# A change to a kernel

A Trainium2 kernel in raw Bass. Each change is traced through the code before it is run; then its result is given, and at the end why.

## The inputs

From the reference program:

~~~python
D_MODEL = 2048
BATCH = 1
SEQ = 512
DEPTH = 1
DEC_BATCH = 8
DEC_SEQ = 1
PAST_LEN = 4096
PAGE_SIZE = 128
GROUP_WIDTH = D_MODEL // 4
SSD_WIDTH = GROUP_WIDTH
SSD_HEAD_DIM = 64
SSD_HEADS = SSD_WIDTH // SSD_HEAD_DIM
SSD_GROUPS = 2
SSD_STATE = 64
SSD_CONV = 4
SSD_CHUNK = 128
XBC_WIDTH = SSD_WIDTH + 2 * SSD_GROUPS * SSD_STATE
S5_WIDTH = GROUP_WIDTH
S5_CH = 16
S5_GROUPS = S5_WIDTH // S5_CH
S5_STATE = 64
SC_WIDTH = GROUP_WIDTH
SC_CONV = 3
POOL_WIDTH = GROUP_WIDTH
POOL_WINDOWS = (2, 4, 8, 16)
POOL_GROUP = POOL_WIDTH // len(POOL_WINDOWS)
POOL_HIST = max(POOL_WINDOWS) - 1
N_MEM = 256
XA_HEADS = 4
XA_HEAD_DIM = D_MODEL // XA_HEADS
D_FF = 4 * D_MODEL
EPS = 1e-6
IN_SPLIT_SIZES = (SSD_WIDTH, XBC_WIDTH, SSD_HEADS, S5_WIDTH, SC_WIDTH, SC_WIDTH, SC_WIDTH, POOL_WIDTH)
IN_WIDTH = sum(IN_SPLIT_SIZES)
kernel_name = 'hymba_ssd_s5_conv_pool_step'
~~~

The reference program's inputs, by name, type and shape:

~~~text
x_prompt: float32 [1, 512, 2048]
x_sample: float32 [8, 1, 2048]
mem_prompt: float32 [1, 256, 2048]
state_ssd_conv: float32 [1, 8, 3, 768]
state_ssd: float32 [1, 8, 8, 64, 64]
state_s5_re: float32 [1, 8, 32, 64]
state_s5_im: float32 [1, 8, 32, 64]
state_sconv: float32 [1, 8, 2, 512]
state_pool: float32 [1, 8, 15, 512]
cache_mem_k: float32 [1, 8, 256, 4, 512]
cache_mem_v: float32 [1, 8, 256, 4, 512]
norm_mix_g: float32 [1, 2048]
w_in: float32 [1, 2048, 3848]
ssd_conv_w: float32 [1, 4, 768]
ssd_conv_b: float32 [1, 768]
ssd_dt_bias: float32 [1, 8]
ssd_a_log: float32 [1, 8]
ssd_d: float32 [1, 8]
s5_lam_re: float32 [1, 32, 64]
s5_lam_im: float32 [1, 32, 64]
s5_log_dt: float32 [1, 32]
s5_b_re: float32 [1, 32, 64, 16]
s5_b_im: float32 [1, 32, 64, 16]
s5_c_re: float32 [1, 32, 16, 64]
s5_c_im: float32 [1, 32, 16, 64]
s5_d: float32 [1, 512]
s5_w_glu: float32 [1, 512, 512]
s5_b_glu: float32 [1, 512]
sc_conv_w: float32 [1, 3, 512]
pool_w: float32 [1, 4, 128, 128]
pool_scale: float32 [1, 512]
mix_out_g: float32 [1, 2048]
w_out: float32 [1, 2048, 2048]
norm_xa_g: float32 [1, 2048]
norm_mem_g: float32 [1, 2048]
w_q: float32 [1, 2048, 2048]
w_k: float32 [1, 2048, 2048]
w_v: float32 [1, 2048, 2048]
w_o: float32 [1, 2048, 2048]
norm_mlp_g: float32 [1, 2048]
w_up: float32 [1, 2048, 8192]
w_down: float32 [1, 8192, 2048]
final_norm_g: float32 [2048]
~~~

## The kernel

This version passes the check below. Parts that the changes do not touch are left out, as marked.

~~~python
from contextlib import ExitStack
import numpy as np
import concourse.bass as bass
from concourse import mybir
from concourse.alu_op_type import AluOpType as ALU
F32 = mybir.dt.float32
F32R = mybir.dt.float32r
ACT = mybir.ActivationFunctionType
AX = mybir.AxisListType
P = 128
D = 2048
KT = D // P
SEQ = 512
NS = 8
TOK = SEQ + NS
# ... lines 16 to 19 left out
DFF = 4 * D
EPS = 1e-6
# ... lines 22 to 30 left out
PH = 15
C_Z, C_XBC, C_DT, C_U5, C_B, C_C, C_HV, C_POOL = 0, 512, 1280, 1288, 1800, 2312, 2824, 3336
IN_W = 3848
T_KV, T_OUT, T_Q, T_O, T_MLP = 15, 31, 39, 47, 55
N_CHUNK = DFF // D
T_END = T_MLP + 16 * N_CHUNK
O_KV, O_OUT, O_Q, O_O, O_MLP = 30, 38, 54, 70, 86
# ... lines 38 to 70 left out
class Steps:
    def __init__(self, eng, own):
        self.eng, self.own, self.n, self.loop_i, self.per = eng, own, {}, [], {}
    def __call__(self, ins, sem=None):
        sem = sem or self.own
# ... lines 76 to 81 left out
    def enter(self, i, per):
        self.loop_i.append((i, {s: c for s, c in per}))
# ... lines 84 to 89 left out
def build(nc, io, consts_ap, outs):
# ... lines 91 to 101 left out
    R_A = R_H + KT * TOK * 4
# ... lines 103 to 108 left out
    def small(name, shape, dt=F32):
        n = 4
        for s in shape[1:]:
            n *= s
        t = at(name, shape, here["at"], dt)
        here["at"] += (n + 31) // 32 * 32
        assert here["at"] <= 229344, here["at"]
        return t
    ctx = ExitStack()
    with ctx:
        def sem(name):
            return ctx.enter_context(nc.semaphore(name))
# ... lines 121 to 141 left out
        mnat = at("mnat", [P, 2, D], R_B + 32768)
        msq = at("msq", [P, D], R_B + 24576)
# ... lines 144 to 146 left out
        s5nat = at("s5nat", [NS, 2, D], R_H)
# ... lines 148 to 157 left out
        sm = at("sm", [P, 24, NST], R_B + 12288)
# ... lines 159 to 174 left out
        BU = R_B + 32768
# ... lines 176 to 192 left out
        ht = at("ht", [P, 32, 64], R_A + 58368)
# ... lines 194 to 201 left out
        selG = at("selG", [8, 4, P], BU + 23296)
# ... lines 203 to 222 left out
        ynat = at("ynat", [P, 5, D], R_A)
        idn = small("idn", [P, P])
        ones = small("ones", [P, P])
        causal = small("causal", [P, P])
        mks = small("mks", [P, 112])
        gains = small("gains", [P, 6, KT])
        cvw = small("cvw", [P, 6, 4])
        cvb = small("cvb", [P, 6])
        scw = small("scw", [P, 4, 3])
        c4 = small("c4", [P, 4, 4])
        dtb = small("dtb", [NH, 4])
        rB = small("rB", [P, TOK])
        ssq = small("ssq", [P, TOK])
        sqt = small("sqt", [P, TOK])
        upr = at("upr", [P, TOK], here["at"])
        dtr = small("dtr", [NH, TOK])
        dwt = small("dwt", [P, KT, NH])
        dwh = small("dwh", [P, KT, NH], F32R)
        dwl = small("dwl", [P, KT, NH], F32R)
        convS = small("convS", [P, 6, 24])
        scS = small("scS", [P, 4, 16])
        plS = small("plS", [P, 4, NS])
        h0 = small("h0", [P, 2, NST, NS])
        sde = small("sde", [NH, 8])
        scn = small("scn", [P, 4, 10])
        cvt = small("cvt", [P, 6, 11])
        plt = small("plt", [P, 4, 23])
        s5o = small("s5o", [P, 2, NS + 1, NST])
        rmem = small("rmem", [P, 8])
        s5p = small("s5p", [P, 8, NST])
        smx = small("smx", [P, 16])
        hsq = at("hsq", [P, TOK], here["at"])
        xrow = at("xrow", [40, 384], here["at"])
        yrow = at("yrow", [NS, GW], here["at"])
        pr = small("pr", [P, NMEM])
# ... lines 258 to 263 stand in the diff
        s.cst_in = sem("cst_in")
        s.gain_in = sem("gain_in")
        s.row_tr = sem("row_tr")
        s.pair_ev = sem("pair_ev")
        s.par_ev = sem("par_ev")
        s.par_in = sem("par_in")
# ... lines 270 to 282 left out
        s.tile_free = sem("tile_free")
# ... lines 284 to 288 left out
        s.ss_done = sem("ss_done")
        s.stat_mm = sem("stat_mm")
        s.inv_done = sem("inv_done")
        s.r_ready = sem("r_ready")
# ... lines 293 to 321 left out
        s.glu_in = sem("glu_in")
# ... lines 323 to 329 left out
        s.pl_ev = sem("pl_ev")
        s.cv_in0 = sem("cv_in0")
        s.sc_in0 = sem("sc_in0")
        s.sc_in1 = sem("sc_in1")
        s.pu0 = sem("pu0")
# ... lines 335 to 341 stand in the diff
        s.cv_act = sem("cv_act")
        s.dt_ask = sem("dt_ask")
        s.dt_act = sem("dt_act")
        s.dt_done = sem("dt_done")
        s.tm_tr = sem("tm_tr")
# ... lines 347 to 407 left out
        s.so_tr = sem("so_tr")
        s.so_ev = sem("so_ev")
        s.up_sq = sem("up_sq")
        s.hid_hi = sem("hid_hi")
        s.hid_lo = sem("hid_lo")
# ... lines 413 to 418 stand in the diff
        s.pool_own = sem("pool_own")
        raw_rdy = (s.raw0, s.raw1)
        x_in = (s.x_in0, s.x_in1, s.x_in2, s.x_in3)
        pj = (s.pj0, s.pj1)
        kv_out = (s.kv0, s.kv1)
# ... lines 424 to 432 left out
        def lin_tile(b):
            return lin[:, 2 * b:2 * b + 2, 0:HALF]
        def kp(w):
            return w.rearrange("(k p) n -> p k n", p=P)
        def mm_n(f, e):
            return 1 + 5 * f + e
        def dv_n(f, e):
# ... lines 440 to 447 stand in the diff
        block = ctx.enter_context(nc.Block())
        @block.sync
        def _(sp):
            def load_tokens(c):
                sp.dma_start(xnat[:, 0:4, 512 * c:512 * c + 512],
                             io["x_prompt"].rearrange("(t p) n -> p t n", p=P)[:, :, 512 * c:512 * c + 512]).then_inc(x_in[c], 16)
            load_tokens(0)
            sp.dma_start(xnat[0:NS, 4, :], io["x_sample"]).then_inc(x_in[0], 16)
            def load_first(pos):
                if pos >= 2:
                    sp.wait_ge(s.w_hi, pos - 1)
                    sp.wait_ge(s.w_lo, pos - 1)
                slot = FIRST[pos]
                sp.dma_start(raw[:, pos % 2, :].rearrange("p (k n) -> p k n", n=P),
                             kp(io["w_in"])[:, 8 * (slot % 2):8 * (slot % 2) + 8,
                                            C_U5 + P * (slot // 2):C_U5 + P * (slot // 2) + P]).then_inc(raw_rdy[pos % 2], 16)
            def load(T, slot, src, shape):
                sp.wait_ge(s.w_hi, 4 * T + (slot - 1))
                sp.wait_ge(s.w_lo, 4 * T + (slot - 1))
                dst = raw[:, slot % 2, :].rearrange("p (k n) -> p k n", n=shape)
                sp.dma_start(dst, src).then_inc(raw_rdy[slot % 2], 16)
            def load_pair(T, w, col, k0=0, turned=0):
                load_slots(T, w, col, range(4), k0, turned)
            def load_slots(T, w, col, slots, k0=0, turned=0):
                for slot in slots:
                    load(T, slot, kp(w)[:, bass.ds(k0 + 8 * ((slot + turned) % 2), 8), bass.ds(col + P * (slot // 2), P)], P)
            def dma(out, in_, sm):
                sp.dma_start(out, in_).then_inc(sm, 16)
# ... lines 476 to 482 left out
            dma(ones[:], consts_ap[:, 128:256], s.cst2_in)
            dma(causal[:], consts_ap[:, 256:384], s.cst2_in)
            dma(mks[:], consts_ap[:, 384:496], s.cst2_in)
# ... lines 486 to 488 left out
            with sp.Fori(1, 10) as p:
                load_pair(p, io["w_in"], 256 * p + C_U5)
            with sp.Fori(0, 3) as p:
                load_pair(p + 10, io["w_in"], 256 * p)
            sp.wait_ge(s.s5_y, 4)
            for i in range(2):
                sp.dma_start(mnat[:, i, :], io["mem"][P * i:P * i + P, :]).then_inc(s.mem_in, 16)
            with sp.Fori(3, 5) as p:
                load_pair(p + 10, io["w_in"], 256 * p)
            for m, w in enumerate(("w_v", "w_k")):
                with sp.Fori(0, 4) as b:
                    for u in range(8):
                        load(2 * b + (T_KV + 8 * m + u // 4), u % 4,
                             kp(io[w])[:, 2 * u:2 * u + 2, bass.ds(512 * b, 512)], 512)
            for p in range(8):
                load_pair(p + T_OUT, io["w_out"], 256 * p, 0, 1)
            def load_piece(hd, i):
                n = 16 * hd + i
                kv, b = i // NS, i % NS
                if n >= 4:
                    j = n - 4
                    if (j % 16) < NS:
                        sp.wait_ge(s.ss_ev, NS * (j // 16) + j % 16 + 1)
                    else:
                        sp.wait_ge(s.spv, NS * (j // 16) + j % 16 - NS + 1)
                else:
                    sp.wait_ge(s.split_lo, 32 + 16)
                src = io["cache_k" if kv == 0 else "cache_v"][b].rearrange("(m p) n -> p m n", p=P)
                sp.dma_start(piece[:, n % 4, :, :], src[:, :, XAD * hd:XAD * hd + XAD]).then_inc(pc_in[n % 4], 16)
# ... lines 518 to 520 left out
            for hd in range(XAH):
                for i in range(4):
                    load_piece(hd, i)
                if hd < XAH - 1:
                    T, w, c0 = T_Q + 2 * hd + 3, io["w_q"], 512 * hd + 768
                    load_slots(T, w, c0, (0, 1))
                    load_piece(hd, 4)
                    load_piece(hd, 5)
                    load_slots(T, w, c0, (2,))
                    load_piece(hd, 6)
                    load_piece(hd, 7)
                    load_slots(T, w, c0, (3,))
# ... lines 533 to 542 left out
                    load_piece(hd, i)
            with sp.Fori(1, 8) as p:
                load_pair(p + T_O, io["w_o"], 256 * p)
            with sp.Fori(0, N_CHUNK) as c:
                with sp.Fori(0, 8) as p:
                    load_pair(16 * c + p + T_MLP, io["w_up"], 2048 * c + 256 * p)
# ... lines 549 to 555 stand in the diff
            sp.wait_ge(s.out_st, 16 * N_OUT)
        @block.gpsimd
        def _(pool):
            step = Steps(pool, s.pool_own)
            def lo_unit(T, slot):
                pool.wait_ge(s.w_hi, 4 * T + slot + 1)
# ... lines 562 to 570 left out
            step(pool.memset(ssq[:], 0.0))
            lo_first(0)
            lo_first(1)
            for k in range(KT):
                pool.wait_ge(s.sq_done, k + 1)
                step(pool.tensor_tensor(ssq[:], ssq[:], sqt[:], ALU.add), s.ss_done)
# ... lines 577 to 600 left out
        def _(act):
            step = Steps(act, s.act_own)
            def hi_units(first, last, T0=T_KV):
                for g in range(first, last):
# ... lines 605 to 607 left out
                    act.activation(whi[:, slot, :], raw[:, slot % 2, :], ACT.Copy).then_inc(s.w_hi, 1)
            def hi_first(pos):
                act.wait_ge(raw_rdy[pos % 2], 16 * (pos // 2 + 1))
                act.activation(whi[:, FIRST[pos], :], raw[:, pos % 2, :], ACT.Copy).then_inc(s.w_hi, 1)
            def hi_turn(T):
                hi_slots(T, range(4))
            def hi_slots(T, slots):
                for slot in slots:
                    act.wait_ge(raw_rdy[slot % 2], 32 * T + 16 * (slot // 2 + 1))
                    act.wait_ge(s.pe_unit, 4 * T + (slot - 3))
                    act.activation(whi[:, slot, :], raw[:, slot % 2, :], ACT.Copy).then_inc(s.w_hi, 1)
            def dma(out, in_, sm):
                act.dma_start(out, in_).then_inc(sm, 16)
            dma(idn[:], consts_ap[:, 0:128], s.cst_in)
            for i, g in enumerate(("norm_mix_g", "mix_out_g", "norm_xa_g", "norm_mem_g", "norm_mlp_g", "final_norm_g")):
# ... lines 623 to 627 left out
            for i, g in enumerate(("s5_lam_re", "s5_lam_im")):
# ... lines 629 to 632 left out
            for i, g in enumerate(("s5_d", "s5_b_glu", "pool_scale")):
                rows(94 + 4 * i, 4, io[g].rearrange("(k p) -> k p", p=P))
            def split_tile(n, k, src, g):
                act.activation(mov[n // KT][:, k, :], src, ACT.Copy, scale=gains[:, g, k:k + 1]).then_inc(s.split_hi, 1)
                if n >= 1:
                    act.wait_ge(s.ss_done, n)
# ... lines 639 to 641 left out
            step(act.activation(gains[:].rearrange("p a b -> p (a b)"), lin[:, 0, 0:96], ACT.Copy))
            def parameters():
                act.wait_ge(s.row_tr, 2)
                t = lin[:, 2, 0:106]
                for out, src in ((s5p[:, 5, :], t[:, 0:16]), (c4[:, 0, :], t[:, 16:20]),
# ... lines 647 to 651 left out
                    act.activation(out, src, ACT.Copy).then_inc(s.par_ev, 1)
            parameters()
            for k in range(KT):
                for pos in ((0, 1), (2,), (3,))[k] if k < 3 else ():
                    hi_first(pos)
                if k == 12:
                    act.wait_ge(s.cst2_in, 96)
                    act.activation(dwh[:], dwt[:], ACT.Copy).then_inc(s.dt_hi, 1)
# ... lines 660 to 663 left out
            def root(n):
                act.wait_ge(s.inv_done, n + 1)
                act.activation(rB[:], rB[:], ACT.Sqrt).then_inc(s.r_ready, 1)
            hi_slots(1, (0,))
            root(0)
# ... lines 669 to 675 left out
            def turn_u(f):
                act.wait_ge(s.tile_free, f + 1)
# ... lines 678 to 692 left out
            act.wait_ge(s.ss_done, KT)
# ... lines 694 to 703 left out
            for i in range(3):
                act.activation(sm[:, 10 + i, :], sm[:, 0, :], ACT.Exp, scale=float(2 << i)).then_inc(s.s5_act, 1)
            act.wait_ge(s.s5_ask, 3)
            act.activation(ang[:, 1, :, :], ang[:, 0, :, :], ACT.Sin).then_inc(s.s5_act, 1)
            act.activation(ang[:, 2, :, :], ang[:, 0, :, :], ACT.Sin, scale=0.5).then_inc(s.s5_act, 1)
# ... lines 709 to 718 left out
            def s5_weights(f):
                act.wait_ge(s.s5_mm, mm_n(f, 1))
                for c in range(2):
                    act.activation(etw[:, c, :, :].rearrange("p a b -> p (a b)"), aux[:, c, :], ACT.Copy).then_inc(s.s5_ac, 1)
                act.wait_ge(s.s5_mm, mm_n(f, 2))
                act.wait_ge(s.fp_st, 16 * (f + 1))
                act.activation(fw[:], aux[:, 2, 0:P], ACT.Copy).then_inc(s.s5_ac, 1)
# ... lines 726 to 731 left out
            def s5_rows_out(f):
                if f >= 1:
                    act.wait_ge(s.ys_st, 144 * f)
                for i in range(2):
                    act.wait_ge(s.s5_mm, mm_n(f, 4 + i))
                    act.activation(yc[:, i:8:2, :], aux[:, 2 + i, 0:4 * NY].rearrange("p (a b) -> p a b", a=4),
                                   ACT.Copy).then_inc(s.s5_ac, 1)
# ... lines 739 to 752 left out
            def mem_rows(g):
                for k in range(4 * g, 4 * g + 4):
                    act.wait_ge(s.mem_tr, k + 1)
                    act.activation(memh[:, k, :], aux[:, k % 4, 0:NMEM], ACT.Copy,
                                   scale=gains[:, 3, k:k + 1]).then_inc(s.mem_hi, 1)
            def store_tile(t):
                act.wait_ge(s.tile_free, t + 1)
                src = stg[:, t % 2, :] if t >= 6 else (sqt[:], ssq[:])[t % 2]
                dma(uscr[in_row(t):in_row(t) + P, :], src, pj[t % 2])
            def hi_s5(T):
                for slot in range(4):
# ... lines 764 to 775 left out
                    if n == 51:
# ... lines 777 to 779 left out
                        act.activation(rmem[:, 2:4], rmem[:, 2:4], ACT.Sqrt).then_inc(s.mem_r, 1)
            def kv_store(b):
                act.wait_ge(s.tile_free, O_KV + b + 1)
# ... lines 783 to 799 left out
            def load_short(i):
                for j, c0 in enumerate((C_C, C_HV, C_B)):
                    o = 2 if j == 0 else 0
                    dma(scb[:, i % 2, j, o:o + TOK], uscr[c0 + P * i:c0 + P * i + P, :], sc_in[i % 2])
# ... lines 804 to 808 left out
                load_conv(i)
            load_short(0)
            load_short(1)
            hi_units(4, 6)
            act.wait_ge(s.s5_y, 4)
            for i in range(4):
# ... lines 815 to 821 stand in the diff
                               bias=dtw[:, 3, CH * c + CH - 1:CH * c + CH]).then_inc(s.dt_act, 1)
            act.activation(sde[:, 0:8], sde[:, 0:8], ACT.Exp).then_inc(s.dt_act, 1)
            dma(plw[:], io["pool_w"].rearrange("g c d -> c g d"), s.pl_in)
            load_pool(0)
            load_pool(1)
# ... lines 827 to 829 left out
            act.activation(cvt[:], xb[:, :, SEQ:SEQ + 11], ACT.Copy).then_inc(s.tails, 1)
# ... lines 831 to 839 left out
            for j, rows in enumerate((sde[:, 0:8], dtw[:, 2, SEQ:TOK])):
# ... lines 841 to 880 left out
            def pool_tail(i):
                act.activation(plt[:, i, :], pu[:, i % 2, SEQ:PH + TOK], ACT.Copy).then_inc(s.tails, 1)
# ... lines 883 to 899 left out
            def norm_squares(j, ready, count):
                act.wait_ge(ready, count)
                for i in range(4):
                    act.wait_ge(s.ss_done, KT + 4 * j + max(i - 1, 0))
# ... lines 904 to 906 left out
            root(1)
# ... lines 908 to 910 left out
            root(2)
# ... lines 912 to 914 left out
            root(3)
# ... lines 916 to 948 left out
            def mix_hi(k):
                act.activation(mixh[:, k, :], y[:, k, :], ACT.Copy).then_inc(s.split_hi, 1)
# ... lines 951 to 953 left out
            root(4)
# ... lines 955 to 974 left out
            for j, n in enumerate(("re", "im")):
# ... lines 976 to 986 left out
            def residual_pair(m, n, t, mo, g):
                for i in range(2):
                    act.wait_ge(s.tile_free, t + (i + 1))
                    act.wait_ge(s.ss_done, n + i)
                    src = flat(h)[:, bass.ds(TOK * (m + i), TOK)]
                    act.activation(flat(mo)[:, bass.ds(TOK * (m + i), TOK)], src, ACT.Copy,
                                   scale=gains[:, g, bass.ds(m + i, 1)]).then_inc(s.split_hi, 1)
                    act.activation(sqt[:], src, ACT.Square).then_inc(s.sq_done, 1)
            with act.Fori(0, 8) as p:
                hi_turn(p + (T_OUT + 1))
                residual_pair(2 * p, 2 * p + 2 * KT, 2 * p + O_OUT, ah, 2)
# ... lines 998 to 1001 left out
            root(5)
# ... lines 1003 to 1006 left out
            def o_hi(first, last):
                for k in range(first, last):
                    act.activation(oh[:, k, :], q[:, k, :], ACT.Copy).then_inc(s.oh_hi, 1)
            for hd in range(XAH):
# ... lines 1011 to 1014 left out
                for tt in range(4):
# ... lines 1016 to 1019 left out
                    act.activation(pr[:], aux[:, 2, 0:NMEM], ACT.Exp, scale=SCALE,
# ... lines 1021 to 1029 left out
                act.activation(prs[:], aux[0:NS, 2, 0:NMEM], ACT.Exp, scale=SCALE, bias=smx[0:NS, 5:6],
# ... lines 1031 to 1037 left out
            with act.Fori(0, 8) as p:
                hi_turn(p + (T_O + 1))
                residual_pair(2 * p, 2 * p + 3 * KT, 2 * p + O_O, mh, 4)
            root(6)
            def up_pair(c, p):
                hi_turn(16 * c + p + (T_MLP + 1))
                for i in range(2):
                    act.wait_ge(s.tile_free, 32 * c + 2 * p + (O_MLP + i + 1))
                    step(act.activation(hsq[:], upr[:], ACT.Square), s.up_sq)
                    act.activation(fh[:, bass.ds(2 * p + i, 1), :], hsq[:], ACT.Copy).then_inc(s.hid_hi, 1)
            with act.Fori(0, N_CHUNK - 1) as c:
                step.enter(c, [(s.up_sq, 16)])
                with act.Fori(0, 8) as p:
                    step.enter(p, [(s.up_sq, 2)])
                    up_pair(c, p)
                step.leave(8)
                with act.Fori(0, 8) as p:
                    hi_turn(16 * c + p + (T_MLP + 9))
            step.leave(N_CHUNK - 1)
            with act.Fori(0, 8) as p:
                step.enter(p, [(s.up_sq, 2)])
                up_pair(N_CHUNK - 1, p)
            step.leave(8)
            L = 16 * (N_CHUNK - 1)
            def last_pair(p):
                for i in range(2):
                    act.wait_ge(s.tile_free, 2 * p + (O_MLP + 32 * (N_CHUNK - 1) + 16 + i + 1))
                    act.wait_ge(s.ss_done, 2 * p + (4 * KT + i))
                    act.activation(sqt[:], flat(h)[:, bass.ds(TOK * (2 * p + i), TOK)], ACT.Square).then_inc(s.sq_done, 1)
            with act.Fori(0, 7) as p:
# ... lines 1068 to 1081 stand in the diff
            def out_unit(T, i, half, t, hi, lo, ready, order):
                if half == 0 and not (isinstance(t, int) and t < 2):
                    pe.wait_ge(s.tile_free, t - 1)
                slot = 2 * i + half
                pe.wait_ge(s.w_lo, 4 * T + slot + 1)
                for n in range(8 * half, 8 * half + 8):
# ... lines 1088 to 1092 left out
                    for part, (w, m) in enumerate(((wh, hi), (wh, lo), (wl, hi))):
                        for f in range(2):
                            mm = pe.matmul(lin[:, 2 * i + f, 0:HALF], w, m[:, k, HALF * f:HALF * f + HALF],
                                           start=(n == 0 and part == 0), stop=(n == KT - 1 and part == 2))
                mm.then_inc(s.pe_unit, 1)
            def out_tile(T, i, t, hi, lo, ready, order=range(KT)):
                for half in range(2):
                    out_unit(T, i, half, t, hi, lo, ready, order)
            def pair(T, t, hi, lo, ready=None, order=range(KT)):
                out_tile(T, 0, t, hi, lo, ready, order)
                out_tile(T, 1, t + 1, hi, lo, ready, order)
            def statistics(n, count, bank):
                pe.wait_ge(s.ss_done, count)
                for f in range(2):
                    mm = pe.matmul(aux[:, bank + f, 0:HALF], ones[:], ssq[:, HALF * f:HALF * f + HALF],
                                   start=True, stop=True)
                mm.then_inc(s.stat_mm, 1)
            pe.wait_ge(s.cst_in, 16)
            pe.wait_ge(s.gain_in, 16 * 8)
            pe.transpose(lin[:, 0, 0:96], grow[:], idn[0:96, 0:96]).then_inc(s.row_tr, 1)
            for k in range(KT + 2):
                if k < KT:
                    if k % 4 == 0:
                        pe.wait_ge(x_in[k // 4], 16 if k else 32)
                    if k == 2:
                        pe.wait_ge(s.par_in, 16 * N_ROWS)
                        pe.wait_ge(s.pair_ev, 1)
                        pe.transpose(lin[:, 2, 0:106], prow[:], idn[0:106, 0:106]).then_inc(s.row_tr, 1)
# ... lines 1121 to 1123 left out
                    for i in range(4):
                        pe.transpose(aux[:, b, P * i:P * i + P], xnat[:, i, P * k:P * k + P], idn[:])
                    pe.transpose(aux[:, b + 1, 0:NS], xnat[0:NS, 4, P * k:P * k + P], idn[0:NS, 0:NS]).then_inc(s.x_tr, 1)
# ... lines 1127 to 1132 left out
                if kk >= 0:
                    pe.wait_ge(s.split_lo, kk + 1)
                    for i in range(2):
# ... lines 1136 to 1138 left out
                        for part, (w, m) in enumerate(((wh, xh), (wh, xl), (wl, xh))):
                            for f in range(2):
                                mm = pe.matmul(lin[:, 2 * i + f, 0:HALF], w, m[:, kk, HALF * f:HALF * f + HALF],
# ... lines 1142 to 1147 left out
            statistics(0, KT, 2)
            pe.wait_ge(s.dt_lo, 1)
            for kk in range(KT):
                for n, (w, m) in enumerate(((dwh, xh), (dwh, xl), (dwl, xh))):
# ... lines 1152 to 1156 left out
            def s5_weights(f):
                pe.wait_ge(s.pool_own, 1 + 6 * (f + 1))
                pe.wait_ge(s.s5_dv, dv_n(f, 1))
                for c in range(2):
                    for i in range(4):
                        mm = pe.transpose(aux[:, c, P * i:P * i + P], eb[:, c, i, :, :].rearrange("p a b -> p (a b)"), idn[:])
# ... lines 1163 to 1194 left out
            def kv_units(first, last):
                for g in range(first, last):
                    b, u = g // 8, g % 8
                    if u == 0:
                        pe.wait_ge(s.tile_free, O_KV + b - 1)
# ... lines 1200 to 1209 left out
            def keys(hd):
                pe.wait_ge(s.kh_in, 16 * hd + 16)
                if hd == 0:
                    pe.wait_ge(s.inv_done, 6)
# ... lines 1214 to 1220 left out
            def attention(hd):
# ... lines 1222 to 1228 left out
                pe.wait_ge(s.tile_free, O_Q + 4 * hd + 4)
                def prob_t(tt):
# ... lines 1231 to 1234 left out
                    for m in range(2):
                        mm = pe.transpose(aux[:, 3, P * m:P * m + P], pr[:, P * m:P * m + P], idn[:])
                    mm.then_inc(s.p_tr, 1)
                def query_rows(b):
                    if b >= 2:
                        pe.wait_ge(s.ss_ev, 8 * hd + b - 1)
                    for d in range(4):
                        mm = pe.matmul(aux[:, b % 2, P * d:P * d + P],
                                       q[:, f0 + d, SEQ + b:SEQ + b + 1].to_broadcast([P, P]), idn[:],
# ... lines 1244 to 1261 left out
                for d in range(4):
# ... lines 1263 to 1271 left out
                    if d == 1:
                        pe.wait_ge(s.p_exp, 4 * hd + 4)
                        for m in range(2):
                            mm = pe.transpose(aux[0:NS, 2, P * m:P * m + P], ssc[:, m, :], idn[:])
# ... lines 1276 to 1278 left out
                for m in range(2):
                    mm = pe.transpose(aux[:, 3, 256 + 8 * m:264 + 8 * m], prs[:, P * m:P * m + P], idn[0:NS, 0:NS])
# ... lines 1281 to 1293 left out
                for d in range(4):
                    mm = pe.transpose(aux[:, 3, 288 + 8 * d:296 + 8 * d], po[:, P * d:P * d + P], idn[0:NS, 0:NS])
# ... lines 1296 to 1302 left out
            for i in range(6):
                pe.transpose(aux[:, 0, 24 * i:24 * i + 24], cvnat[:, P * i:P * i + P], idn[0:24, 0:24])
            for i in range(4):
                pe.transpose(aux[:, 0, 144 + 16 * i:160 + 16 * i], scnat[:, P * i:P * i + P], idn[0:16, 0:16])
# ... lines 1307 to 1309 left out
            for c in range(2):
                for st in range(NST):
                    mm = pe.transpose(aux[:, 1, 128 * c + 8 * st:128 * c + 8 * st + 8],
                                      s5nat[:, c, P * st:P * st + P], idn[0:NS, 0:NS])
            mm.then_inc(s.st_tr, 1)
            pe.wait_ge(s.s5_ask, 4)
            pe.wait_ge(s.inv_done, 1)
            pe.wait_ge(s.st_ev, 1)
            for c in range(2):
                for f in range(4):
                    mm = pe.transpose(aux[:, c, P * f:P * f + P], cexp[:, c, f, :, :].rearrange("p a b -> p (a b)"), idn[:])
            mm.then_inc(s.s5_mm, 1)
            def mem_turn(g):
                if g == 0:
                    pe.wait_ge(s.mem_in, 32)
                for k in range(4 * g, 4 * g + 4):
                    if k >= 4:
                        pe.wait_ge(s.mem_lo, k - 3)
                    for i in range(2):
                        mm = pe.transpose(aux[:, k % 4, P * i:P * i + P], mnat[:, i, P * k:P * k + P], idn[:])
                    mm.then_inc(s.mem_tr, 1)
            for n in range(4, 52):
                for at_, what in ((S5_A, s5_weights), (S5_B, s5_sums), (S5_C, s5_rows), (MEM_AT, mem_turn)):
                    if n in at_:
                        what(at_.index(n))
                w_in_unit(n)
# ... lines 1336 to 1342 stand in the diff
                if i >= 2:
                    pe.wait_ge(s.glu_sig, i - 1)
                for f in range(2):
                    for k in range(4):
                        mm = pe.matmul(aux[:, 2 * (i % 2) + f, 0:HALF], wglu[:, k, P * i:P * i + P],
# ... lines 1348 to 1352 left out
            for c in range(NC):
                for j, row in enumerate((2, 5, 3)):
                    mm = pe.transpose(aux[:, 0, 32 * c + 8 * j:32 * c + 8 * j + 8],
                                      dtw[:, row, CH * c:CH * c + CH], idn[0:NH, 0:NH])
            pe.wait_ge(s.cv_act, 6)
            for i in range(6):
                r, c0 = 32 * (i // 3), P + P * (i % 3)
                mm = pe.matmul(aux[r:r + NS, 0, c0:c0 + P], xc[:, i, SEQ:TOK], idn[:], start=True, stop=True)
            mm.then_inc(s.tm_tr, 1)
            for c in range(NC):
                mm = pe.transpose(aux[:, 1, P * c:P * c + P], xc[:, 4, CH * c:CH * c + CH], idn[:])
            mm.then_inc(s.tm_tr, 1)
            for g in range(2):
                r = 64 * g
                for c in range(NC):
                    mm = pe.matmul(aux[:, 2 + g, P * c:P * c + P], xc[r:r + 64, 4, CH * c:CH * c + CH],
# ... lines 1369 to 1375 stand in the diff
                if j < 2:
                    pe.wait_ge(s.sm_ev, j + 1)
                else:
                    pe.wait_ge(s.ea_act, j - 1)
                pe.matmul(aux[:, 2 + j % 2, :], selG[:, j, :], dtw[:, 3, 0:SEQ], start=True, stop=True).then_inc(s.ea_mm, 1)
# ... lines 1381 to 1394 left out
            statistics(1, KT + 4, 2)
            kv_units(30, 33)
            statistics(2, KT + 8, 2)
            kv_units(33, 36)
            statistics(3, KT + 12, 2)
            for c in range(NC):
                if c == 0:
                    pe.wait_ge(s.pl_ev, 4)
                for i in range(4):
                    mm = pe.transpose(aux[:, 0, P * i:P * i + P], xc[:, i, CH * c:CH * c + CH], idn[:])
# ... lines 1405 to 1411 left out
            def running_sums(hd):
                if hd >= 2:
                    pe.wait_ge(s.g_pre, hd - 1)
                pe.matmul(aux[:, hd % 2, :], idn[0:NH, hd:hd + 1].to_broadcast([NH, P]), dtw[:, 3, 0:SEQ],
# ... lines 1416 to 1418 left out
            pe.wait_ge(s.inv_done, 4)
# ... lines 1420 to 1441 left out
            for i in range(4):
                mm = pe.transpose(aux[:, 2, NS * i:NS * i + NS], yrow[:, P * i:P * i + P], idn[0:NS, 0:NS])
            mm.then_inc(s.y_mm, 1)
            pe.wait_ge(s.g_pre, 8)
            for i in range(4):
                mm = pe.transpose(aux[:, 0, P * i:P * i + P], hst[:, NC, P * i:P * i + P], idn[:])
            for c in range(2):
                pe.transpose(aux[:, 1, P * c:P * c + P], s5o[:, c, 0:NS, :].rearrange("p j i -> p (j i)"), idn[:])
                mm = pe.transpose(aux[0:NST, 1, 256 + P * c:256 + P * c + P], s5o[:, c, NS, :], idn[:])
            mm.then_inc(s.ps_tr, 1)
            pe.wait_ge(s.y_ev, 4)
            statistics(4, KT + 16, 2)
            kv_units(63, 64)
            pe.wait_ge(s.inv_done, 5)
            pe.wait_ge(s.tails, 5)
            for i in range(4):
                pe.transpose(aux[0:23, 2, P * i:P * i + P], plt[:, i, :], idn[:])
                mm = pe.transpose(aux[0:10, 3, P * i:P * i + P], scn[:, i, :], idn[:])
            pe.wait_ge(s.ps_ev, 1)
            for i in range(6):
                mm = pe.transpose(aux[0:11, i // 3, P * (i % 3):P * (i % 3) + P], cvt[:, i, :], idn[:])
# ... lines 1463 to 1467 left out
            statistics(5, 3 * KT, 2)
# ... lines 1469 to 1476 left out
            out_tile(T_MLP, 0, O_MLP, mh, ml, (s.split_lo, 3 * KT))
            statistics(6, 4 * KT, 2)
            out_tile(T_MLP, 1, O_MLP + 1, mh, ml, None)
            with pe.Fori(1, 8) as p:
                pair(p + T_MLP, 2 * p + O_MLP, mh, ml)
            with pe.Fori(0, 8) as p:
                pair(p + (T_MLP + 8), 2 * p + (O_MLP + 16), fh, fl, (s.hid_lo, 0))
            with pe.Fori(1, N_CHUNK) as c:
                with pe.Fori(0, 8) as p:
# ... lines 1486 to 1501 stand in the diff
            def tt(out, a, b, op, sm=None):
                step(v.tensor_tensor(out, a, b, op), sm)
            def ts(out, a, s1, s2=None, op0=ALU.mult, op1=None, sm=None):
                if op1 is None:
                    step(v.tensor_scalar(out, a, s1, None, op0), sm)
                else:
                    step(v.tensor_scalar(out, a, s1, s2, op0, op1), sm)
            def stt(out, a, sc, b, op0, op1, sm=None):
                step(v.scalar_tensor_tensor(out=out, in0=a, scalar=sc, in1=b, op0=op0, op1=op1), sm)
            def cp(out, a, sm=None):
                step(v.tensor_copy(out, a), sm)
            def inverse(n, width, bank):
                v.wait_ge(s.stat_mm, n + 1)
                ts(halves(rB[:]), aux[:, bank:bank + 2, 0:HALF], 1.0 / width, EPS, ALU.mult, ALU.add)
                step(v.reciprocal(rB[:], rB[:]), s.inv_done)
            v.wait_ge(s.gain_in, 16 * 8)
            cp(prow[0:20, :].rearrange("r (h n) -> r h n", h=2), pair2[:].unsqueeze(2).to_broadcast([20, 2, 64]), s.pair_ev)
            for k in range(KT + 1):
# ... lines 1520 to 1523 left out
                if k >= 1:
                    v.wait_ge(s.split_hi, k)
                    stt(xl[:, k - 1, :], xT[:, k - 1, :], gains[:, 0, k - 1:k], xh[:, k - 1, :].bitcast(F32),
                        ALU.mult, ALU.subtract, s.split_lo)
            step.n[s.ss_done] = KT
            v.wait_ge(s.dt_hi, 1)
            tt(dwl[:], dwt[:], dwh[:].bitcast(F32), ALU.subtract, s.dt_lo)
            inverse(0, D, 2)
            v.wait_ge(s.r_ready, 1)
            def evict_u(t):
# ... lines 1534 to 1536 left out
                elif t < 6:
                    out = (sqt[:], ssq[:])[t % 2]
# ... lines 1539 to 1542 left out
                tt(halves(out), lin_tile(t % 2), halves(rB[:]), ALU.mult, s.tile_free)
# ... lines 1544 to 1553 left out
            for k in range(9):
                ts(ang[:, 3, k, :], sm[:, 1, :], float(2 ** k))
            a0, a3 = ang[:, 0, :, :], ang[:, 3, :, :]
            ts(a0, a3, float(1 / (2 * np.pi)), ROUND, ALU.mult, ALU.add)
            ts(a0, a0, -ROUND, None, ALU.add)
            for c in (PI2_A, PI2_B, PI2_C):
                stt(a3, a0, -c, a3, ALU.mult, ALU.add)
            ts(a0, a3, PI_IN, -PI_IN, ALU.min, ALU.max, s.s5_ask)
            v.wait_ge(s.s5_act, 7)
            tt(ang[:, 2, :, :], ang[:, 2, :, :], ang[:, 2, :, :], ALU.mult)
            ts(ang[:, 2, :, :], ang[:, 2, :, :], -2.0, 1.0, ALU.mult, ALU.add)
# ... lines 1565 to 1570 left out
            step(v.reciprocal(sm[:, 2, :], sm[:, 2, :]))
            ts(sm[:, 4, :], s5p[:, 1, :], -1.0, None, ALU.add)
# ... lines 1573 to 1584 left out
            for (x1, x2, op), out in (((fr, fi, ALU.subtract), 0), ((fi, fr, ALU.add), 1)):
# ... lines 1586 to 1588 left out
                for hh in range(2):
                    ts(bexp[:, out, :, hh, :], b2[:, out, :, :], mks[:, 2 + hh:3 + hh])
            for c in range(2):
                ts(cexp[:, c, :, :, :], cnat[:, c, :, :].unsqueeze(2).to_broadcast([P, 4, 2, 64]), -1.0 if c else 1.0,
# ... lines 1593 to 1595 left out
            tt(halves(dtr[:]), aux[0:NH, 0:2, 0:HALF], halves(rB[0:NH, :]), ALU.mult, s.dt_ev)
# ... lines 1597 to 1827 left out
            def pool_rows(i, w):
# ... lines 1829 to 1834 left out
                for d in range(i + 1):
                    sh, lo = 1 << d, PH - (w - (2 << d))
# ... lines 1837 to 1845 left out
                stt(o[:, SEQ:TOK], o[:, SEQ:TOK], 1.0 / w, u[:, n:n + NS], ALU.mult, ALU.subtract, s.mx_pool)
            for i in range(5):
                if i < 4:
                    pool_rows(i, POOL_W[i])
                if i >= 1:
                    v.wait_ge(s.pl_mm, i)
                    ts(halves(y[:, 11 + i, :]), aux[:, 0:2, 0:HALF], c4[:, 3, i - 1:i], sm=s.pl_ev)
# ... lines 1853 to 1855 left out
            def norm_sum(j):
                if j > 0:
                    v.wait_ge(s.stat_mm, j + 1)
                for i in range(4):
                    v.wait_ge(s.sq_done, KT + 4 * j + i + 1)
                    if i == 0:
                        cp(ssq[:], sqt[:], s.ss_done)
                    else:
                        tt(ssq[:], ssq[:], (sqt, hsq)[i % 2][:], ALU.add, s.ss_done)
            def norm_apply(j):
                v.wait_ge(s.r_ready, 2 + j)
                for i in range(4):
                    k = 4 * NORM_ORDER[j] + i
                    stt(y[:, k, :], y[:, k, :], gains[:, 1, k:k + 1], rB[:], ALU.mult, ALU.mult, s.mixn)
# ... lines 1870 to 1879 left out
            for j in range(3):
                inverse(1 + j, GW, 2)
# ... lines 1882 to 1901 left out
            def g_pre(hd):
# ... lines 1903 to 1905 left out
                for c in range(NC):
                    w = slice(CH * c, CH * c + CH)
                    ts(gm[:, hd % 2, w], aux[:, hd % 2, w], tm[:, 2, c, hd:hd + 1], 0.0, ALU.add, ALU.min,
# ... lines 1909 to 1913 left out
            ts(r64[:, 0:32], r64[:, 0:32], s64[:, 1:2])
            tt(ht[:], r64[:, 0:32].unsqueeze(2).to_broadcast([P, 32, 64]),
               r64[:, 32:96].unsqueeze(1).to_broadcast([P, 32, 64]), ALU.mult)
            stt(hs[:].rearrange("p a b -> p (a b)"), hs[:].rearrange("p a b -> p (a b)"), s64[:, 0:1],
                ht[:].rearrange("p a b -> p (a b)"), ALU.mult, ALU.add)
            tt(ht[:], hs[:], r64[:, 96:160].unsqueeze(1).to_broadcast([P, 32, 64]), ALU.mult)
            step(v.tensor_reduce(y64[:], ht[:], AX.X, ALU.add), s.ss_y)
            for hd in range(NH):
# ... lines 1922 to 1928 left out
                if hd % 2 == 1:
                    i = hd // 2
                    v.wait_ge(s.y_mm, hd + 1)
                    stt(y[:, i, 0:SEQ], xc[:, i, 0:SEQ], c4[:, 0, i:i + 1], aux[:, 2 + i % 2, :], ALU.mult, ALU.add, s.y_ev)
# ... lines 1933 to 1936 left out
            for i in range(4):
                o = y[:, i, SEQ:TOK]
                stt(o, xc[:, i, SEQ:TOK], c4[:, 0, i:i + 1], aux[:, 2, NS * i:NS * i + NS], ALU.mult, ALU.add)
# ... lines 1940 to 1947 left out
            inverse(4, GW, 2)
# ... lines 1949 to 1956 left out
            norm_apply(3)
            for n in range(8, KT):
                mix_lo(n)
            v.wait_ge(s.ps_tr, 2)
            cp(ocv[:].rearrange("r (a b) p -> r a (b p)", a=2), aux[0:11, 0:2, 0:384])
# ... lines 1962 to 1968 stand in the diff
                    ht = flat(h)[:, w]
                    tt(halves(ht), lin_tile(i), halves(ht), ALU.add, s.tile_free)
                    if lo is not None:
                        v.wait_ge(s.split_hi, n + (i + 1))
                        stt(flat(lo[0])[:, w], ht, gains[:, g, bass.ds(m + i, 1)], flat(lo[1])[:, w].bitcast(F32),
                            ALU.mult, ALU.subtract, s.split_lo)
# ... lines 1975 to 1980 stand in the diff
                    step.enter(p, [(s.tile_free, 2), (s.ss_done, 2)] + ([(s.split_lo, 2)] if lo else []))
                    residual_pair(p + T0, 2 * p, 2 * p + n0, lo, g)
                    step.leave(8)
            residual(T_OUT, 2 * KT, (al, ah), 2)
            inverse(5, D, 2)
            def evict_q(t):
                v.wait_ge(s.pe_unit, 4 * T_Q + 2 * t + 2)
                if t == 0:
                    v.wait_ge(s.r_ready, 6)
                tt(halves(q[:, t, :]), lin_tile(t % 2), halves(rB[:]), ALU.mult, s.tile_free)
# ... lines 1991 to 1997 left out
            for hd in range(XAH):
# ... lines 1999 to 2001 left out
                for t4 in range(4):
# ... lines 2003 to 2008 left out
                    ts(smx[:, 1:2], smx[:, 0:1], -SCALE, sm=s.p_ask)
# ... lines 2010 to 2019 left out
                    step(v.reciprocal(smx[:, 3:4], smx[:, 2:3]))
                    ts(pr[:], pr[:], smx[:, 3:4], sm=s.p_ev)
# ... lines 2022 to 2033 left out
                for d in range(4):
# ... lines 2035 to 2037 left out
                    if d == 1:
# ... lines 2039 to 2041 left out
                        ts(smx[0:NS, 5:6], smx[0:NS, 4:5], -SCALE, sm=s.sp_ask)
                v.wait_ge(s.sp_exp, hd + 1)
                step(v.reciprocal(smx[0:NS, 7:8], smx[0:NS, 6:7]))
                ts(prs[:], prs[:], smx[0:NS, 7:8], sm=s.sp_ev)
# ... lines 2046 to 2056 left out
            inverse(6, D, 2)
            v.wait_ge(s.r_ready, 7)
            def up_pair(T, c, p):
                for i in range(2):
                    v.wait_ge(s.pe_unit, 4 * T + (2 * i + 2))
                    n = 16 * c + 2 * p
                    stt(halves(upr[:]), lin_tile(i), 0.0, halves(rB[:]), ALU.max, ALU.mult, s.tile_free)
                    v.wait_ge(s.hid_hi, n + (i + 1))
                    w = bass.ds(TOK * (2 * p + i), TOK)
                    tt(flat(fl)[:, w], hsq[:], flat(fh)[:, w].bitcast(F32), ALU.subtract, s.hid_lo)
            per_up = [(s.tile_free, 2), (s.hid_lo, 2)]
            with v.Fori(0, N_CHUNK - 1) as c:
                step.enter(c, [(s.hid_lo, 16), (s.tile_free, 32)])
                with v.Fori(0, 8) as p:
                    step.enter(p, per_up)
                    up_pair(16 * c + p + T_MLP, c, p)
                    step.leave(8)
                with v.Fori(0, 8) as p:
                    step.enter(p, [(s.tile_free, 2)])
                    residual_pair(16 * c + p + (T_MLP + 8), 2 * p, None, None, None)
                    step.leave(8)
                step.leave(N_CHUNK - 1)
            L = N_CHUNK - 1
            with v.Fori(0, 8) as p:
                step.enter(p, per_up)
# ... lines 2082 to 2095 stand in the diff
    "x_prompt": (SEQ, D), "x_sample": (NS, D), "mem_prompt": (NMEM, D), "state_ssd_conv": (24, 768),
    "state_ssd": (NS, NH, 4096), "state_s5_re": (NS, D), "state_s5_im": (NS, D), "state_sconv": (16, GW),
    "state_pool": (NS * PH, GW), "cache_mem_k": (NS, NMEM, D), "cache_mem_v": (NS, NMEM, D),
    "norm_mix_g": (D,), "w_in": (D, IN_W), "ssd_conv_w": (4, 768), "ssd_conv_b": (768,), "ssd_dt_bias": (NH,),
    "ssd_a_log": (NH,), "ssd_d": (NH,), "s5_lam_re": (32, 64), "s5_lam_im": (32, 64), "s5_log_dt": (32,),
    "s5_b_re": (32, 64, 16), "s5_b_im": (32, 64, 16), "s5_c_re": (32, 16, 64), "s5_c_im": (32, 16, 64),
    "s5_d": (GW,), "s5_w_glu": (GW, GW), "s5_b_glu": (GW,), "sc_conv_w": (3, GW), "pool_w": (4, P, P),
    "pool_scale": (GW,), "mix_out_g": (D,), "w_out": (D, D), "norm_xa_g": (D,), "norm_mem_g": (D,),
    "w_q": (D, D), "w_k": (D, D), "w_v": (D, D), "w_o": (D, D), "norm_mlp_g": (D,), "w_up": (D, DFF),
    "w_down": (DFF, D), "final_norm_g": (D,),
}
_SHORT = {"mem_prompt": "mem", "cache_mem_k": "cache_k", "cache_mem_v": "cache_v"}
_OUT = [
    ("y_prompt", (SEQ, D), (1, SEQ, D)), ("y_sample", (NS, D), (NS, 1, D)),
# ... lines 2110 to 2112 left out
    ("p_mem_k", (NMEM, D), (1, 1, NMEM, XAH, XAD)), ("p_mem_v", (NMEM, D), (1, 1, NMEM, XAH, XAD)),
# ... lines 2114 to 2117 left out
def kernel(**inputs):
# ... lines 2119 to 2122 left out
    for name, shape in _IN.items():
        a = np.ascontiguousarray(inputs[name]).reshape(shape)
        arrays["in_" + name] = a
        io[_SHORT.get(name, name)] = nc.dram_tensor("in_" + name, shape, mybir.dt.from_np(a.dtype), kind="ExternalInput").ap()
# ... lines 2127 to 2132 left out
~~~

## The check

Each version is built for the chip and then run in the instruction-level simulator with its race detector on. The run must end, and the outputs must be finite and agree with the reference within bounds. A version can fail by a data race, a semaphore race, a deadlock, NaN or inf, wrong values, a read of memory that it has not written, or a refusal by the build. The simulator fills memory that was never written with NaN and refuses most reads of bytes that still belong to an earlier tile. The race detector takes semaphore waits and drains, with what follows from them, as order. Queue order serves between TensorE's matmuls and transposes, except in the row-tile case below; on another engine it does not order a compute instruction's write after an earlier compute instruction's read, whatever the distance. It also counts as data races, when nothing orders them, two engines on one PSUM bank and 32-partition quadrant, reads included; two matmuls from different row tiles of one tiling mode into one bank and quadrant; and two Pool instructions in which different Q7 cores both read or both write the same 16 partitions, the cores being counted from each operand's start partition. A wait on an engine's compute instruction covers its earlier compute instructions. Most reads of SBUF or PSUM bytes last written under another tensor's name are refused, padding included.

## Change 1, to the kernel above

~~~diff
--- before.py
+++ after.py
@@ -258,6 +258,7 @@
         prs = small("prs", [NS, NMEM])
         pTd = small("pTd", [P, 2, NS, NS])
         ssc = small("ssc", [P, 2, NS])
+        rT = small("rT", [P, 8])
         lin = ctx.enter_context(nc.psum_tensor("lin", [P, 4, 512], F32))
         aux = ctx.enter_context(nc.psum_tensor("aux", [P, 4, 512], F32))
         s = Signals()
@@ -335,7 +336,6 @@
         s.pu1 = sem("pu1")
         s.z_in0 = sem("z_in0")
         s.z_in1 = sem("z_in1")
-        s.sel_in = sem("sel_in")
         s.cst2_in = sem("cst2_in")
         s.cv_in1 = sem("cv_in1")
         s.cv_acc = sem("cv_acc")
@@ -413,6 +413,7 @@
         s.f_ev = sem("f_ev")
         s.f_tr = sem("f_tr")
         s.f_nat = sem("f_nat")
+        s.f_dve = sem("f_dve")
         s.pe_own = sem("pe_own")
         s.act_own = sem("act_own")
         s.dve_own = sem("dve_own")
@@ -440,8 +441,13 @@
             return 1 + 3 * f + e
         def ac_n(f, e):
             return 5 * f + e
-        def copied(k):
-            return k + 1 + (k + 1) // 4
+        turned_units = [(c, t) for c in range(4) for t in range(5)]
+        def turned_bank(m):
+            return aux[:, m % 7, :] if m % 7 < 4 else lin[:, m % 7 - 4, :]
+        def by_act(m):
+            return m % 2 == 0
+        def taken(m, act_):
+            return sum(by_act(i) == act_ for i in range(m))
         def in_row(t):
             return C_U5 + P * t if t < 20 else P * (t - 20)
         ctx.enter_context(nc.allow_non_contiguous_dma(reason="small parameters and states"))
@@ -549,7 +555,8 @@
                 with sp.Fori(0, 8) as p:
                     load_pair(16 * c + p + (T_MLP + 8), io["w_down"], 256 * p, 16 * c)
             for c in range(4):
-                sp.wait_ge(s.f_nat, copied(4 * c + 3))
+                sp.wait_ge(s.f_nat, taken(5 * c + 5, True))
+                sp.wait_ge(s.f_dve, taken(5 * c + 5, False))
                 w = slice(512 * c, 512 * c + 512)
                 dma(outs["y_prompt"].rearrange("(t p) n -> p t n", p=P)[:, :, w], ynat[:, 0:4, w], s.out_st)
                 dma(outs["y_sample"][:, w], ynat[0:NS, 4, w], s.out_st)
@@ -815,7 +822,7 @@
                 act.activation(y[:, 4 + i, :], y[:, 4 + i, :], ACT.Gelu_apprx_tanh).then_inc(s.glu_act, 1)
             act.wait_ge(s.s5_fin, 1)
             dma(wglu[:], kp(io["s5_w_glu"]), s.glu_in)
-            dma(selG[:], consts_ap[0:8, 512:1024].rearrange("k (j m) -> k j m", j=4), s.sel_in)
+            dma(selG[:], consts_ap[0:8, 512:1024].rearrange("k (j m) -> k j m", j=4), s.glu_in)
             act.wait_ge(s.dt_ask, 2)
             for c in range(NC):
                 act.activation(dtw[:, 4, CH * c:CH * c + CH], dtw[:, 3, CH * c:CH * c + CH], ACT.Exp, scale=-1.0,
@@ -1068,14 +1075,15 @@
                 hi_turn(p + (T_MLP + L + 9))
                 last_pair(p)
             last_pair(7)
-            root(7)
-            for k in range(KT):
-                act.wait_ge(s.f_tr, k + 1)
-                step(act.activation(ynat[:, 0:4, P * k:P * k + P],
-                                    aux[:, 2 * (k % 2), :].rearrange("p (t n) -> p t n", t=4), ACT.Copy), s.f_nat)
-                if k % 4 == 3:
-                    c0 = P * (k - 3)
-                    step(act.activation(ynat[0:NS, 4, c0:c0 + 512], aux[0:NS, 1 + 2 * (k // 4 % 2), :], ACT.Copy), s.f_nat)
+            act.wait_ge(s.inv_done, 8)
+            act.activation(rT[:, 0:5], rT[:, 0:5], ACT.Sqrt).then_inc(s.r_ready, 1)
+            act.wait_ge(s.r_ready, 8)
+            for m, (c, t) in enumerate(turned_units):
+                if by_act(m):
+                    n = P if t < 4 else NS
+                    act.wait_ge(s.f_tr, m + 1)
+                    act.activation(ynat[0:n, t, 512 * c:512 * c + 512], turned_bank(m)[0:n, :], ACT.Copy,
+                                   scale=rT[0:n, t:t + 1]).then_inc(s.f_nat, 1)
         @block.tensor
         def _(pe):
             step = Steps(pe, s.pe_own)
@@ -1336,7 +1344,7 @@
             pe.wait_ge(s.mem_lo, KT)
             kv_units(0, 6)
             pe.wait_ge(s.glu_act, 4)
-            pe.wait_ge(s.glu_in, 16)
+            pe.wait_ge(s.glu_in, 32)
             for i in range(4):
                 if i == 2:
                     kv_units(6, 7)
@@ -1369,7 +1377,6 @@
                                    xc[r:r + 64, 5, CH * c:CH * c + CH], start=True, stop=True)
                 mm.then_inc(s.sc_mm, 1)
             kv_units(14, 15)
-            pe.wait_ge(s.sel_in, 16)
             for j in range(4):
                 if j >= 2:
                     kv_units(13 + j, 14 + j)
@@ -1486,16 +1493,26 @@
                     pair(16 * c + p + T_MLP, 32 * c + 2 * p + O_MLP, mh, ml)
                 with pe.Fori(0, 8) as p:
                     pair(16 * c + p + (T_MLP + 8), 32 * c + 2 * p + (O_MLP + 16), fh, fl, (s.hid_lo, 16 * c))
-            statistics(7, 5 * KT, 2)
-            for k in range(KT):
-                pe.wait_ge(s.f_ev, k + 1)
-                if k >= 2:
-                    pe.wait_ge(s.f_nat, copied(k - 2))
-                b = 2 * (k % 2)
+            def token_sums():
+                pe.wait_ge(s.ss_done, 5 * KT)
+                for t in range(5):
+                    n = P if t < 4 else NS
+                    mm = pe.matmul(lin[0:n, 3, t:t + 1], ssq[:, P * t:P * t + n], ones[:, 0:1], start=True, stop=True)
+                mm.then_inc(s.stat_mm, 1)
+            for m, (c, t) in enumerate(turned_units):
+                if m == 6:
+                    pe.wait_ge(s.tile_free, O_MLP + 32 * N_CHUNK)
+                    token_sums()
+                pe.wait_ge(s.f_ev, 4 * c + 4)
+                if m >= 7:
+                    if by_act(m - 7):
+                        pe.wait_ge(s.f_nat, taken(m - 6, True))
+                    else:
+                        pe.wait_ge(s.f_dve, taken(m - 6, False))
+                n = P if t < 4 else NS
                 for i in range(4):
-                    pe.transpose(aux[:, b, P * i:P * i + P], h[:, k, P * i:P * i + P], idn[:])
-                pe.transpose(aux[0:NS, 1 + 2 * (k // 4 % 2), P * (k % 4):P * (k % 4) + P], h[:, k, SEQ:TOK],
-                             idn[:]).then_inc(s.f_tr, 1)
+                    mm = pe.transpose(turned_bank(m)[0:n, P * i:P * i + P], h[:, 4 * c + i, P * t:P * t + n], idn[:])
+                mm.then_inc(s.f_tr, 1)
         @block.vector
         def _(v):
             step = Steps(v, s.dve_own)
@@ -1962,7 +1979,7 @@
             cp(opl[:], aux[0:23, 2, :])
             cp(osc[:], aux[0:10, 3, :], s.ps_ev)
             v.wait_ge(s.h_in, 48)
-            def residual_pair(T, m, n, lo, g):
+            def residual_pair(T, m, n, lo, g, final=False):
                 for i in range(2):
                     v.wait_ge(s.pe_unit, 4 * T + (2 * i + 2))
                     w = bass.ds(TOK * (m + i), TOK)
@@ -1975,6 +1992,8 @@
                     if n is not None:
                         v.wait_ge(s.sq_done, (4 * KT if lo is None else 0) + n + (i + 1))
                         tt(ssq[:], ssq[:], sqt[:], ALU.add, s.ss_done)
+                    if final:
+                        ts(ht, ht, gains[:, 5, bass.ds(m + i, 1)], sm=s.f_ev)
             def residual(T0, n0, lo, g):
                 step(v.memset(ssq[:], 0.0))
                 with v.Fori(0, 8) as p:
@@ -2082,14 +2101,21 @@
                 up_pair(p + (T_MLP + 16 * L), L, p)
                 step.leave(8)
             step(v.memset(ssq[:], 0.0))
+            step(v.memset(rT[:], 1.0))
             with v.Fori(0, 8) as p:
-                step.enter(p, [(s.tile_free, 2), (s.ss_done, 2)])
-                residual_pair(p + (T_MLP + 16 * L + 8), 2 * p, 2 * p, None, None)
+                step.enter(p, [(s.tile_free, 2), (s.ss_done, 2), (s.f_ev, 2)])
+                residual_pair(p + (T_MLP + 16 * L + 8), 2 * p, 2 * p, None, None, True)
                 step.leave(8)
-            inverse(7, D, 2)
+            v.wait_ge(s.stat_mm, 8)
+            ts(rT[:, 0:4], lin[:, 3, 0:4], 1.0 / D, EPS, ALU.mult, ALU.add)
+            ts(rT[0:NS, 4:5], lin[0:NS, 3, 4:5], 1.0 / D, EPS, ALU.mult, ALU.add)
+            step(v.reciprocal(rT[:, 0:5], rT[:, 0:5]), s.inv_done)
             v.wait_ge(s.r_ready, 8)
-            for k in range(KT):
-                stt(h[:, k, :], h[:, k, :], gains[:, 5, k:k + 1], rB[:], ALU.mult, ALU.mult, s.f_ev)
+            for m, (c, t) in enumerate(turned_units):
+                if not by_act(m):
+                    n = P if t < 4 else NS
+                    v.wait_ge(s.f_tr, m + 1)
+                    ts(ynat[0:n, t, 512 * c:512 * c + 512], turned_bank(m)[0:n, :], rT[0:n, t:t + 1], sm=s.f_dve)
 N_ROWS = 8
 N_OUT = 8
 _IN = {
~~~

### Trace

1. Hunks in order.
- `rT`, [P, 8] fp32, is 32 bytes more of `small` space, placed after `ssc`.
- `sel_in` goes and `f_dve` comes.
- `copied` is replaced by `turned_units` (20 pairs), `turned_bank` (aux 0-3, then lin 0-2), `by_act` and `taken`.
- SP output waits now use `f_nat` and `f_dve`.
- The `selG` DMA now increments `glu_in`.
- ACT: `root(7)` becomes a Sqrt on `rT`, followed by ten scaled copies of even units.
- PE: `glu_in` is waited for at 32 and the `sel_in` wait is gone. `statistics(7)` becomes `token_sums` in lin bank 3, and transposes run per (c, t).
- DVE: `residual_pair` gains `final`, scaling `h` in place with `f_ev`. Then come `rT` arithmetic and ten odd copies.

2. `glu_in`. Two DMAs of 16 each feed it, and the printed wait is `pe.wait_ge(s.glu_in, 32)`. Only the full total is awaited, so mixing of partial increments cannot satisfy it early. The `selG` matmul comes later on PE, after this wait, which replaces the deleted one. No starved wait is visible.

3. Space for `rT`. The base of the `small` area is in left-out lines, so the total cannot be formed; growth is 32 bytes. Does `hsq` (2080 bytes from the start of `pr`) reach it? `pr` and `prs` take 1024 each, so `hsq` ends 32 bytes into `pTd`, which is 512 bytes. `rT` lies past `pTd` and `ssc`, clear of it.

4. `rT` contents. `step(v.memset(rT[:], 1.0))` fills all partitions. The four token columns cover 128 rows, and column 4 covers rows 0:8 only. The reciprocal over `rT[:, 0:5]` therefore reads 1.0 in rows 8 and up of column 4, which is finite. Sqrt follows on ACT after `inv_done` 8: indices 0 to 6 give seven, and this reciprocal is the eighth. `stat_mm` 8 and `r_ready` 8 count the same way. ACT's own `wait_ge(s.r_ready, 8)` orders its scale reads after the Sqrt, and DVE waits for the same value.

5. In-place scale of `h`. Could DVE overwrite `ht` while ACT squares it? DVE first passes `sq_done >= 4*KT + n + i + 1`, which ACT's Square of that tile increments. So the write follows the read. The loop's `step.enter` lists `tile_free`, `ss_done` and `f_ev`, two each, matching the body. Most of the body of `__call__` is left out.

6. Token sums. `ss_done >= 5*KT` = 80: 16 initially, 16 in the group norms, 16 for each of three residuals. Output `lin[0:n, 3, t:t+1]` is `ssq` columns times ones, one sum per token on its own partition, as the transposed layout needs. Five starts clear bits in one bank, but nothing accumulates and the Trainium skill's PSUM page says data stays. Lin bank 3 belongs to the last tile; `tile_free >= 86 + 128 = 214` comes before the sums. That bank is free by then.

7. Does the same protection cover lin banks 0 and 1? The banks for m = 0 to 6 are aux 0, 1, 2, 3, lin 0, 1, 2. The `tile_free` wait is under `if m == 6`. Units m = 4, pair (0, 4), and m = 5, pair (1, 0), come before it. Their waits are:
- m = 4: `f_ev >= 4`.
- m = 5: `f_ev >= 8`.
- The reuse wait needs m >= 7, so neither has one.

8. Who last used lin banks 0 and 1? The last pair has c = 3, p = 7, T the last turn, t = 96 + 14 + 102 = 212. Its first tile (212) is matmul'ed into lin 0:2, and its second (213) into lin 2:4. DVE reads the first by `tt(halves(ht), lin_tile(i), halves(ht), ALU.add, s.tile_free)` with i = 0, which raises `tile_free` to 213 and, later, `f_ev` to 15.

9. What has PE awaited by m = 4? `out_unit` for tile 213 does `pe.wait_ge(s.tile_free, t - 1)`, that is 212. That value is reached after tile 211, residual tile 13. It guards banks 2 and 3, whose previous content was tile 211. Tile 212's eviction is increment 213, which PE has not awaited. `f_ev >= 4` and `>= 8` cover residual tiles 3 and 7 only.

10. Could another wait carry the order? `w_lo` for the last turn follows Pool and ACT. ACT's last `hi_turn` runs at p = 6, before `last_pair(6)`, so it has not touched tile 14 of the residual. The `ready` argument is `hid_lo`, incremented in DVE's earlier up phase. ACT's `last_pair(7)` waits for tile 14, but PE waits on nothing from it before m = 6. Lines 1088 to 1092 are left out, but the arguments passed to them name only `hid_lo`.

11. So PE writes `lin[0:8, 0, ...]` at m = 4 and all 128 partitions of lin bank 1 at m = 5, while DVE's read of tile 212 from both banks is ordered only after its matmuls and not before these transposes. In time the 96 matmuls of tile 213 probably leave DVE room, but elapsed time is not order. The pair is a write after an unordered read on one bank and quadrant.

12. Remaining places. For m >= 7, m = 7 reuses aux 0 and waits `f_nat >= taken(1, True)` = 1; m = 8 waits `f_dve >= taken(2, False)` = 1; m = 19 reuses m = 12's bank and waits `f_nat >= taken(13, True)` = 7. Each names the reader of that bank. SP's final waits are 10 and 10, matching ten even and ten odd units. Aux 2 and 3 were last read by `inverse(6)`, long before `f_ev` 4. The scale operands are [n, 1] in SBUF, legal on both engines.

13. Weighing: values, counts and operands otherwise hold. The fault that stands is the missing order between DVE's eviction of tile 212 from lin banks 0 and 1 and the PE transposes of m = 4 and 5; it exists on every schedule as a missing edge. The forecast is a reported data race in PSUM, first at m = 4 on lin bank 0.

Verdict before the run: it fails with a data race (chance of passing: 6 in 100).

### Result

The version failed with a data race.

~~~text
PsumBankConflict: PSUM bank conflict (core 0): PE WRITE(lin) and the earlier DVE READ(lin) both use PSUM bank 0, partitions 0-31, and nothing orders them: the earlier instruction is DVE instruction #1298 and engine PE is only synchronized with DVE instructions through #1295.
Prior Instruction I-14581 : DVE TensorTensor out=[dt.float32@h_49_set:R[DVE_tmp_14588][[8320, 128], [1, 520]]] in=[dt.float32@lin_set:[[2048, 128], [512, 2], [1, 260]], dt.float32@h_49_set:R[DVE_tmp_14588][[8320, 128], [1, 520]]] op=AluOpType.add  update:S[tile_free]++1
Current Instruction I-11809 :  PE Matmult wait:S[f_ev]>=4 out=[dt.float32@lin_set:[[2048, 8], [1, 128]]] in=[dt.float32@idn_149_set:[[128, 128], [1, 128]], dt.float32@h_49_set+512:[[8320, 128], [1, 8]]] start_tensor_calc=True stop_tensor_calc=True is_transpose=True tile_size=(128, 32) tile_position=(0, 0) 
~~~

## Trying a fix

Steps 7 to 11 found it: the PE write with `f_ev` >= 4 is unit m = 4 on lin bank 0, and DVE #1298 is the `lin_tile(i)` read. A repair can await that eviction before m = 4. Moving the existing `tile_free` wait there also covers bank 1 at m = 5.

~~~diff
--- before.py
+++ after.py
@@ -1501,6 +1501,7 @@
                 mm.then_inc(s.stat_mm, 1)
             for m, (c, t) in enumerate(turned_units):
+                if m == 4:
+                    pe.wait_ge(s.tile_free, O_MLP + 32 * N_CHUNK)
                 if m == 6:
-                    pe.wait_ge(s.tile_free, O_MLP + 32 * N_CHUNK)
                     token_sums()
                 pe.wait_ge(s.f_ev, 4 * c + 4)
~~~

The wait for 214 follows the evictions of tiles 212 and 213, so lin banks 0 to 3 are free before m = 4, and the token sums stay covered. DVE reaches 214 from matmuls already issued and never waits for `f_tr` before that, so no deadlock appears. The wait's total is unchanged. What remains is a second fault behind the first, perhaps in the regions that `ynat` shares or in left-out step counting; neither looks likely. Chance of passing: 88 in 100.

The patched version passed the check.

The run confirms that waiting for `tile_free` at 214 before m = 4 removes the reported race and brings no deadlock in the simulator; the patched version was not run on a chip. The patch cures the fault but adds more order than needed: 213 is enough for m = 4 and 5. It gives up the overlap of those two transposed units with the add of tile 213. The printed lines show no further place to mend.

## Why change 1 failed

The rule comes from the message: two engines on one PSUM bank and quadrant need an order between them. In the passing kernel the final transposes wrote only `aux`, so nothing wrote `lin` banks 0 and 1 after DVE's read of tile 212. The change writes them at m = 4 and 5, ahead of its only new `tile_free` wait, at m = 6.

On a chip, the Trainium skill's PSUM page says such accesses collide without arbitration, and a late read could take overwritten data. Tile 213's 96 matmuls would likely hide it; not run.

The trace in hindsight. Steps 7 to 9 decided it and hold. The message confirms the unit and the bank that step 11 named first. The bank 1 conflict at m = 5, predicted in the same step, is not named by the message; it is likely, and the same wait covers it. Step 5 rested on the partly left-out `__call__`, step 10 partly on left-out lines of `out_unit`; the synchronization point in the message supports step 10. The pass of the patched version settles the `glu_in`, `rT`, `token_sums` and bank-reuse doubts for the simulator only.

To carry over. When a change rotates a later stage through PSUM banks that an earlier stage used, check that each bank's first new write is ordered, by a wait or by what follows from one, after the last old access of another engine to the same bank and quadrant. A wait placed at one later trip does not cover the trips before it.
